# A change to a kernel

A Trainium2 kernel in Tile. Each change is traced through the code before it is run; then its result is given, and at the end why.

## The inputs

From the reference program:

~~~python
D_MODEL = 1024
BATCH = 1
SEQ = 2048
DEPTH = 1
CHUNK = 64
N_META = 16
D_CONV = D_MODEL // 2
N_SB_HEADS = 8
SB_HEAD_DIM = 64
D_SB = N_SB_HEADS * SB_HEAD_DIM
D_MIX = D_CONV + D_SB
CONV_WIDTH = 31
Q_BLOCK = 128
D_IN_PROJ = 3 * D_CONV + 4 * D_SB
RMS_EPS = 1e-6
LN_EPS = 1e-5
kernel_name = "hymba_conformer_stickbreaking_trunk"
_drawn_inputs = setup_inputs
def setup_inputs(seed: int = 0) -> dict:
    key = jax.random.key(seed)
    ks = jax.random.split(key, 12)
    f32 = jnp.float32
    nrm = lambda k, shape, s: jax.random.normal(k, shape, f32) * s
    return {
        "x": nrm(ks[0], (BATCH, SEQ, D_MODEL), 1.0),
        "meta_tokens": nrm(ks[1], (N_META, D_MODEL), 1.0),
        "pre_norm_g": 1.0 + nrm(ks[2], (DEPTH, D_MODEL), 0.02),
        "post_norm_g": 1.0 + nrm(ks[3], (DEPTH, D_MODEL), 0.02),
        "w_in": nrm(ks[4], (DEPTH, D_MODEL, D_IN_PROJ), D_MODEL ** -0.5),
        "conv_w": nrm(ks[5], (DEPTH, CONV_WIDTH, D_CONV), CONV_WIDTH ** -0.5),
        "conv_b": nrm(ks[6], (DEPTH, D_CONV), 0.02),
        "conv_ln_g": 1.0 + nrm(ks[7], (DEPTH, D_CONV), 0.02),
        "conv_ln_b": nrm(ks[8], (DEPTH, D_CONV), 0.02),
        "w_pw2": nrm(ks[9], (DEPTH, D_CONV, D_CONV), D_CONV ** -0.5),
        "b_pw2": nrm(ks[10], (DEPTH, D_CONV), 0.02),
        "w_out": nrm(ks[11], (DEPTH, D_MIX, D_MODEL), D_MIX ** -0.5),
    }
def setup_inputs(seed=0):
    import zlib
    import numpy as np
    out = dict(_drawn_inputs(seed))
    spreads = {}
    factors = {'post_norm_g': 4.248,
     'conv_b': 3.023,
     'conv_ln_g': 4.783,
     'conv_ln_b': 5.923,
     'b_pw2': 3.341}
    for name, (base, spread) in spreads.items():
        noise = np.random.default_rng([zlib.crc32(name.encode()), seed]).standard_normal(out[name].shape)
        drawn = base * np.exp(spread * noise) if base else spread * noise
        out[name] = __import__('jax').numpy.asarray(drawn.astype(out[name].dtype))
    for name, factor in factors.items():
        out[name] = (out[name] * factor).astype(out[name].dtype)
    return out
~~~

## The kernel

This version passes the check below. Parts that the changes do not touch are left out, as marked.

~~~python
from collections import deque
from contextlib import ExitStack
import numpy as np
import concourse.bass as bass
import concourse.tile as tile
from concourse import mybir
from concourse._compat import with_exitstack
from concourse.masks import make_identity
F32 = mybir.dt.float32
F32R = mybir.dt.float32r
BF16 = mybir.dt.bfloat16
AF = mybir.ActivationFunctionType
ALU = mybir.AluOpType
PSUM = bass.MemoryType.PSUM
DRAM = bass.MemoryType.DRAM
P = 128
D = 1024
KD = D // P
SEQ = 2048
NM = 16
TC = 512
NCH = SEQ // TC
NTB = TC // P
CC = 512
NJ = CC // P
NH = 8
HD = 64
CW = 31
HIST = CW - 1
NPROJ = 3584
OC = 256
MS = NM + 1
SCALE = HD ** -0.5
EV, WB, RAWS, PR, EHL = 6, 4, 2, 9, 4
APART = (), (), (2, 3), (1, 2, 3)
LAGS, LEAD = 1.5, 0.2
TAP, APART_TAP = 0.67, 1.25
EARLY = 6
LAG = 3
WINDOW = 10.0
BANKS = {"mm": 2, "T": 4, "av": 1, "cv": 1}
G_A, G_B, G_CG, G_Q, G_K, G_V, G_SG = (4 * i for i in range(7))
def slab_keys():
    for g in range(NPROJ // P):
        for k in range(0, KD, 4):
            yield "w_in", g * P, P, k
    for j in range(NJ):
        yield "w_pw2", j * P, P, 0
    for n in range(0, D, OC):
        for k in range(0, KD, 2):
            yield "w_out", n, OC, k
SHARES = (29.8, 172.7), (73.1, 217.8), (116.0, 217.8), (160.4, 138.3)
def extent(ap):
    return ap.offset, ap.offset + sum((n - 1) * abs(d) for d, n in list(ap.ap)[1:])
class Clock:
    def __init__(self):
        self.ready, self.used, self.free, self.rings, self.bufs = {}, {}, {}, {}, {}
        self.dma = 0.0
        self.soon = []
    def writers(self, ap, before=None):
        return [e for e in self.soon if e.touches(e.outs, ap) and (not before or e.n < before)]
    def readers(self, ap):
        return [e for e in self.soon if e.touches(e.ins, ap)]
    def at(self, ap, before=None):
        late = self.writers(ap, before)
        if late:
            return max(e.at() for e in late) + 1.5
        parts = self.ready.get(ap.name)
        if not parts:
            return 0.0
        lo, hi = extent(ap)
        hit = [t for o, t in parts.items() if lo <= o <= hi]
        return max(hit or parts.values())
    def take(self, tag, bufs, name):
        ring = self.rings.setdefault(tag, deque())
        self.bufs[tag] = bufs
        if len(ring) == bufs:
            self.free[name] = self.used.get(ring.popleft(), 0.0)
        ring.append(name)
    def oldest(self, tag, bufs):
        ring = self.rings.get(tag, ())
        return ring[0] if len(ring) == bufs else None
    def next_free(self, tag, n=1):
        ring = self.rings.get(tag, ())
        late = [0.0]
        for name in list(ring)[: max(0, n - (self.bufs.get(tag, n) - len(ring)))]:
            late.append(self.used.get(name, 0.0))
            late += [e.at() + 1.5 for e in self.soon if name in e.names]
        return max(late)
class Later:
    count = 0
    def __init__(self, clock, what, ins, outs, engine, date, room):
        self.clock, self.what, self.ins, self.outs = clock, what, ins, outs
        self.engine, self.date, self.room = engine, date, room
        Later.count += 1
        self.n = Later.count
        self.names = {getattr(a, "name", a) for a in (*ins, *outs)}
    @staticmethod
    def touches(mine, ap):
        for m in mine:
            if isinstance(m, str) or isinstance(ap, str):
                if m == ap:
                    return True
            elif m.name == ap.name:
                (a, b), (c, d) = extent(m), extent(ap)
                if a <= d and c <= b:
                    return True
        return False
    def at(self):
        t = max([self.date] + [self.clock.at(a, self.n) for a in self.ins])
        if self.room:
            t = max(t, self.clock.next_free(self.room))
        return t
class Engine:
    def __init__(self, clock, engine, cost, wait, run):
        self.clock, self.engine, self.cost, self.wait, self.run = clock, engine, cost, wait, run
        self.now = self.work = 0.0
        self.gap = None
    def __getattr__(self, name):
        call = getattr(self.engine, name)
        def issue(out, *args, **kw):
            c = self.clock
            outs = [out] + [kw[k] for k in ("accum_out",) if k in kw]
            ins = [a for a in (*args, *kw.values()) if hasattr(a, "ap")]
# ... lines 125 to 130 left out
            near = [a for a in ins if a.space != DRAM]
            when = max([c.at(a) for a in near] + [c.free.get(out.name, 0.0)]) + self.wait
            if self.gap:
                self.gap(when)
            n = max(int(np.prod(a.shape[1:])) for a in (out, *args) if hasattr(a, "shape"))
            busy, late = self.cost(name, n, kw)
            start = max(self.now, when)
            self.now = start + busy
            self.work += busy
            done = self.now + late
            if name == "dma_start":
                size = 4 * int(np.prod(out.shape))
                c.dma = max(c.dma, start + 1.6) + size / 370e3
                done = c.dma + 0.7
            for a in outs:
                c.ready.setdefault(a.name, {})[a.offset] = done
            for a in (*outs, *near):
                c.used[a.name] = max(c.used.get(a.name, 0.0), done)
            return call(out, *args, **kw)
        return issue
def pe_cost(name, n, kw):
    return max(4.5e-3 + n * 4.41e-4, 0.108 if n >= 64 else 0.06), 0.19
def dve_cost(name, n, kw):
    if "scan" in name:
        return 0.06 + 2.21e-3 * n, 0.085
    return (0.06 if name == "tensor_tensor" else 0.125) + 1.055e-3 * n, 0.085
def act_cost(name, n, kw):
    extra = sum(hasattr(kw.get(k), "ap") for k in ("scale", "bias")) * 0.08
    return 0.07 + 8.33e-4 * n + extra + (0.15 if "accum_out" in kw else 0.0), 0.1
def pool_cost(name, n, kw):
    if "dma" in name:
        return 0.575, 0.0
    if name == "tensor_tensor":
        return (0.52 if n <= 8 else 0.05 + 2.34e-3 * n), 0.06
    return 0.12 + 9e-4 * n, 0.06
def sp_cost(name, n, kw):
    return 0.42, 0.0
class Stream:
    def __init__(self, pieces, engine):
        self.pieces, self.engine, self.done = pieces, engine, 0.0
        self.need = next(pieces, None)
    def at(self):
        return self.need() if self.need else float("inf")
    def go(self):
        before = self.engine.work
        self.need = next(self.pieces, None)
        self.done += self.engine.work - before
@with_exitstack
def trunk(ctx: ExitStack, tc: tile.TileContext, x, meta, cpack, post_g, wpack, out):
    nc = tc.nc
    w_in, w_pw2, w_out = "w_in", "w_pw2", "w_out"
    clock = Clock()
    soon = clock.soon
    def run(e):
        if e in soon:
            soon.remove(e)
            e.what()
    def force(mark):
        for e in clock.writers(mark):
            run(e)
    def when(what, ins, outs=(), engine=None, date=0.0, tag=None):
        soon.append(Later(clock, what, ins, outs, engine, date, tag))
    pe = Engine(clock, nc.tensor, pe_cost, 0.15, run)
    dve = Engine(clock, nc.vector, dve_cost, 0.04, run)
    act = Engine(clock, nc.scalar, act_cost, 0.04, run)
    pool = Engine(clock, nc.gpsimd, pool_cost, 0.04, run)
    sp = Engine(clock, nc.sync, sp_cost, 0.0, run)
    def in_us(t, what, ins=(), outs=()):
        when(what, ins, outs, date=pe.now + t)
    slab_at = {key: wpack[i] for i, key in enumerate(slab_keys())}
    const = ctx.enter_context(tc.tile_pool(name="const", bufs=1))
    sb = ctx.enter_context(tc.tile_pool(name="sb", bufs=1))
    ps = ctx.enter_context(tc.tile_pool(name="ps", bufs=1, space=PSUM))
    dr = ctx.enter_context(tc.tile_pool(name="dr", bufs=1, space=DRAM))
    hold = set()
    def room(tag, bufs):
        while True:
            old = clock.oldest(tag, bufs)
            assert old not in hold, old
            late = [e for e in soon if old in e.names]
            if not late:
                return
            run(late[0])
    def T(tag, shape, bufs, dt=F32):
        room(tag, bufs)
        t = sb.tile(shape, dt, tag=tag, name=tag, bufs=bufs)
        clock.take(tag, bufs, t.name)
        return t
    def PT(tag, shape):
        bufs = BANKS[tag]
        room(tag, bufs)
        t = ps.tile(shape, F32, tag=tag, name=tag, bufs=bufs)
        clock.take(tag, bufs, t.name)
        return t
    def need(*aps, tag=None, given=None, evs=0):
        def at():
            if given and not given():
                return 1e6
            t = max([clock.at(a) for a in aps] + [0.0])
            if tag:
                t = max(t, clock.next_free(tag))
            if evs:
                t = max(t, clock.next_free("ev", evs) - 1.0)
            return t + 0.1
        return at
    ident = const.tile([P, P], F32, name="ident")
    make_identity(nc, ident)
    cp = const.tile([P, NJ * CW + KD + 4 * NJ], F32, name="cp")
    cw = cp[:, 0 : NJ * CW].rearrange("p (j w) -> p j w", w=CW)
    o = NJ * CW
    preg = cp[:, o : o + KD]
    o += KD
    convb = cp[:, o : o + NJ]
    lng = cp[:, o + NJ : o + 2 * NJ]
    lnb = cp[:, o + 2 * NJ : o + 3 * NJ]
    bpw = cp[:, o + 3 * NJ : o + 4 * NJ]
    nhalf = const.tile([P, 1], F32, name="nhalf")
    nc.gpsimd.memset(nhalf, -0.5)
    tri = const.tile([P, TC], F32, name="tri")
    nc.gpsimd.memset(tri, 0.0)
    one = nc.gpsimd.to_reg(1.0)
    nc.gpsimd.affine_select(
        tri[:, TC - P :], tri[:, TC - P :], pattern=[[-1, P]], compare_op=ALU.is_gt, fill=one,
        base=0, channel_multiplier=1,
    )
    vcol = [const.tile([P, NJ, NTB], F32, name=f"vcol{i}") for i in range(2)]
    zcol = const.tile([P, 1], F32, name="zcol")
    nc.gpsimd.memset(zcol, 0.0)
    vm = const.tile([P, 2, NJ, P], F32R, name="vm")
    km = const.tile([P, 2, NJ, 2 * NM], F32R, name="km")
    zt = const.tile([P, TC], F32, name="zt")
    cm = const.tile([P, NTB, NH, MS], F32, name="cm")
    sgm = const.tile([P, NTB, NH, MS], F32, name="sgm")
    ct = [const.tile([P, HIST + TC], F32, name=f"ct{j}") for j in range(NJ)]
    def clear():
        for j in range(NJ):
            nc.gpsimd.memset(ct[j][:, 0 : HIST - NM], 0.0)
        nc.gpsimd.memset(km.bitcast(F32), 0.0)
        nc.gpsimd.memset(vm.bitcast(F32), 0.0)
        nc.gpsimd.memset(cm, 0.0)
        nc.gpsimd.memset(sgm, 0.0)
    kscr = dr.tile([NH, 2, HD, NM + SEQ], F32, name="kscr")
    qscr = dr.tile([NJ, 2, P, NM + SEQ], F32, name="qscr")
    vscr = dr.tile([NJ, NM + SEQ, 2 * P], F32, name="vscr")
    sscr = dr.tile([NCH, NJ, P, TC], F32, name="sscr")
    gscr = dr.tile([NCH, NJ, P, TC], F32, name="gscr")
# ... lines 277 to 279 left out
    def step():
        for e in list(soon):
            if e in soon and e.at() <= pe.now + LEAD and (
                e.engine is None or e.engine.now <= pe.now + LAGS
            ):
                run(e)
        while taps and dve.now + TAP <= pe.now + LAGS:
            tap()
        while taps_apart and pool.now + APART_TAP <= pe.now + LAGS:
            tap_apart()
    def tap():
        if next(taps[0], None) is None:
            taps.popleft()
    def tap_apart():
        if next(taps_apart[0], None) is None:
            taps_apart.popleft()
    def fill_gap(when):
        dve.gap = None
        while taps and dve.now + TAP <= when:
            tap()
        dve.gap = fill_gap
    dve.gap = fill_gap
    def rstd_of(acc, n, eps, rows=P, cols=1):
        v = T("st1", [P, cols], 4)
        pool.tensor_scalar(v[:rows], acc[:rows], 1.0 / n, eps, op0=ALU.mult, op1=ALU.add)
        r = T("st2", [P, cols], 8)
        pool.tensor_tensor(
            r[:rows], v[:rows], nhalf[:rows].to_broadcast([rows, cols]), op=ALU.pow
        )
        return r
    def ev():
        return T("ev", [P, 1 + NM + TC], EV)[:, : NM + TC]
    def sumsq(t, rows=P):
        junk = T("ev", [P, D], EV, BF16)
        acc = T("st0", [P, 1], 4)
        act.activation(junk[:rows], t, AF.Square, accum_out=acc[:rows])
        return acc
    def split(y, hi, lo, eng=pool, then=None):
        def high():
            act.activation(hi, y, AF.Copy)
            when(low, [hi, y], [lo])
        def low():
            eng.tensor_tensor(lo, y, hi.bitcast(F32), op=ALU.subtract)
            if then:
                then()
        when(high, [y], [hi, lo])
    def finish_off(pieces):
        while True:
            try:
                next(pieces)
            except StopIteration as e:
                return e.value
    def specs():
        def cols(g):
            for j in range(NJ):
                yield w_in, (g + j) * P, P, 0, KD
        def proj_specs(c):
            for j in range(NJ):
                yield w_in, (G_B + j) * P, P, 0, KD
                yield w_in, (G_A + j) * P, P, 0, KD
            yield from cols(G_K)
            yield from cols(G_V)
            yield from cols(G_Q)
        def out_specs(k0, k1):
            for n in range(0, D, OC):
                yield w_out, n, OC, k0, k1
        def chunk(c):
            yield from cols(G_SG)
            if c > 0:
                yield from out_specs(0, KD)
            yield from cols(G_CG)
            for j in range(NJ):
                yield w_pw2, j * P, P, 0, NJ
            yield from proj_specs(c + 1) if c + 1 < NCH else out_specs(0, KD - 1)
# ... lines 354 to 363 left out
    wscr = dr.tile([len(again), P, 2, 4 * P], F32, name="wscr")
    place = {key: wscr[i] for i, key in enumerate(again)}
    order = []
    there = set()
    for turn, (w, n0, cols, ka, kb) in specs():
        step_k = 4 * P // cols
        for k0 in range(ka, kb, step_k):
            key = w, n0, cols, k0
            n = (min(k0 + step_k, kb) - k0) * cols
            kept, save = key in there, key not in there and key in place and turn > 0
            if save:
                there.add(key)
            order.append((key, n, kept, save))
    todo_w = deque(order)
    whole = [key for key, n, kept, save in order if not kept]
    at = {key: i for i, key in enumerate(slab_keys())}
    todo_raw = deque(zip(whole[::2], whole[1::2]))
    raws, ready, held, tags = deque(), deque(), [], deque()
    def load_raw():
        while todo_raw and len(raws) < RAWS:
            a, b = todo_raw.popleft()
            assert at[b] == at[a] + 1
            raw = T("wr", [P, 2, 4 * P], RAWS)
            sp.dma_start(raw, wpack[at[a] : at[a] + 2].rearrange("i p n -> p i n"))
            raws.append([raw, 0])
    def prepare(most=WB):
        while most and todo_w:
            if tags.count("w") < WB:
                tag, bufs = "w", WB
            elif not (raws or todo_raw) and tags.count("wr") < RAWS:
                tag, bufs = "wr", RAWS
            else:
                return
            tags.append(tag)
            most -= 1
            key, n, kept, save = todo_w.popleft()
            both = T(tag, [P, 2, 4 * P], bufs, F32R)[:, :, :n]
            if kept:
                sp.dma_start(both.bitcast(F32), place[key][:, :, :n])
            else:
                if not raws:
                    load_raw()
                raw, i = raws[0]
                def keep_it(key=key, both=both):
                    when(
                        lambda: pool.dma_start(place[key], both.bitcast(F32)), [both[:, 1]]
                    )
                split(raw[:, i], both[:, 0], both[:, 1], then=keep_it if save else None)
                raws[0][1] += 1
                if i:
                    raws.popleft()
                    in_us(2.0, load_raw)
            ready.append(
                (key, [both[:, i].rearrange("p (k n) -> p k n", n=key[2]) for i in range(2)])
            )
    def release():
        held.pop()
        tags.popleft()
        prepare()
    def weights(w, n0, cols=P, ka=0, kb=KD):
        parts = []
        for k0 in range(ka, kb, 4 * P // cols):
            if not ready:
                prepare()
            key, both = ready.popleft()
            held.append(key)
            assert key == (w, n0, cols, k0)
            parts.append(both)
        return parts
    def mm3(w, mh, ml, nk, n, last=True, given=None):
        pt = None
        for k0 in range(0, nk, 2):
            ks = range(k0, k0 + 2)
            if given:
                yield need(given=lambda: given(k0 + 1))
            yield need(
                *(t for k in ks for t in (*w[k // 4], mh(k), ml(k))),
                tag=None if pt is not None else "mm",
# ... lines 442 to 452 left out
    def segs(c, with_meta):
        if c == 0 and with_meta:
            h = (NM + TC) // 2
            return [(0, h), (h, h)]
        return [(NM, TC)]
    def new_u():
        u_now[:] = [T(n, [P, KD, NM + TC], 1, F32R) for n in ("uh", "ul")]
    def load_meta():
        m = T("q2", [P, D], 2)[:NM]
        sp.dma_start(m, meta)
        sp.dma_start(cp, cpack)
        return m
    def meta_norm(m):
        r = rstd_of(sumsq(m, NM), D, 1e-6, NM)
        dve.tensor_scalar(m, m, r[:NM], None, op0=ALU.mult)
    def meta_in(m):
        uh, ul = u_now
        yield need(m, tag="T")
# ... lines 471 to 481 left out
    def tok():
        return T("tok", [P, 2, D], 2)
    def load_in(c, half):
        t = tok()
        for b in range(2):
            t0 = c * TC + (2 * half + b) * P
            sp.dma_start(t[:, b], x[t0 : t0 + P, :])
            xs[c, 2 * half + b] = t[:, b]
        for b in range(2):
            norm_in(c, 2 * half + b)
    def norm_in(c, tb):
        t = xs[c, tb]
        def measure():
            acc = sumsq(t)
            when(lambda: rate(acc), [acc])
        def rate(acc):
            r = rstd_of(acc, D, 1e-6)
            when(lambda: scale(r), [r, t], [t])
        def scale(r):
            dve.tensor_scalar(t, t, r, None, op0=ALU.mult)
            keep["scaled", c, tb] = True
        when(measure, [t], tag="ev")
# ... lines 504 to 509 left out
        yield need(given=lambda: all(("scaled", c, tb) in keep for tb in range(NTB)))
# ... lines 511 to 523 left out
    def proj(c, g, evac, with_meta):
        yield need(given=lambda: ("turned", c) in keep and (c or "meta" in keep))
        w = weights(w_in, g * P)
        uh, ul = u_now
        for o, n in segs(c, with_meta):
            pt = yield from mm3(
                w, lambda k: uh[:, k, o : o + n], lambda k: ul[:, k, o : o + n], KD, n,
                o + n == NM + TC,
                (lambda k: k < keep["turned", c]) if keep["turned", c] < KD else None,
            )
            evac(pt, o, n)
# ... lines 535 to 538 left out
            def ev_qk(pt, o, n):
                if not hilo:
                    hilo.extend(T("ehl", [P, NM + TC], EHL, F32R) for _ in range(2))
                hi, lo = hilo
                act.activation(hi[:, o : o + n], pt, AF.Copy)
                dve.tensor_tensor(
                    lo[:, o : o + n], pt, hi[:, o : o + n].bitcast(F32), op=ALU.subtract
                )
# ... lines 547 to 568 left out
    def meta_scores(j, hi, lo):
        pt = PT("T", [P, TC])
        zp = pt[: 2 * NM]
        pe.matmul(zp, km[:, 0, j, :], hi[:, NM:], start=True, stop=False)
        pe.matmul(zp, km[:, 0, j, :], lo[:, NM:], start=False, stop=False)
        pe.matmul(zp, km[:, 1, j, :], hi[:, NM:], start=False, stop=True)
        act.activation(zt[2 * j * NM : 2 * (j + 1) * NM], zp, AF.Copy)
    def in_proj(c):
        base = HIST - NM
        for j in range(NJ):
            sgb = []
            def ev_b(pt, o, n):
                if not sgb:
                    sgb.append(T("ehl", [P, NM + TC], EHL))
                act.activation(sgb[0][:, o : o + n], pt, AF.Sigmoid)
            def ev_a(pt, o, n):
                if c > 0:
                    dve.tensor_copy(ct[j][:, 0:HIST], ct[j][:, TC : TC + HIST])
                dve.tensor_tensor(
                    ct[j][:, base + o : base + o + n], pt, sgb[0][:, o : o + n], op=ALU.mult
                )
            yield from proj(c, G_B + j, ev_b, True)
            yield from proj(c, G_A + j, ev_a, True)
            if j in APART[c]:
                taps_apart.append(conv_apart(c, j))
            else:
                taps.append(conv(c, j))
        yield from qk_proj(c, G_K, kscr, True)
        yield from values(c)
        yield from qk_proj(c, G_Q, qscr, False)
    def values(c):
        for j in range(NJ):
            vts = []
            def ev_v(pt, o, n):
                if not vts:
                    vt = T("ev", [P, 1 + NM + TC], EV)
                    vts.append(vt)
                    if c == 0:
                        pool.memset(vt[:, 0:1], 0.0)
                    else:
                        pool.tensor_copy(
                            vt[:, NM : NM + 1], vcol[(c - 1) % 2][:, j, NTB - 1 :]
                        )
                act.activation(vts[0][:, 1 + o : 1 + o + n], pt, AF.Copy)
            yield from proj(c, G_V + j, ev_v, True)
            def differences(vt, j):
                o = 0 if c == 0 else NM
                dv = T("ev", [P, 1 + NM + TC], EV)[:, : NM + TC]
                pool.tensor_tensor(
                    dv[:, o:], vt[:, o : NM + TC], vt[:, o + 1 :], op=ALU.subtract
                )
                pool.tensor_copy(vcol[c % 2][:, j], vt[:, NM + P :: P])
                when(lambda: turn(dv, j, P, NM, NTB), [dv], ["v"], tag="T")
                if c == 0:
                    when(lambda: turn(dv, j, NM, 0, 1), [dv], ["v"], tag="T")
            def turn(dv, j, rows, t0, nb):
                pt = PT("T", [P, NTB, P])[:rows, :nb]
                for b in range(nb):
                    pe.transpose(pt[:, b], dv[:, t0 + b * rows : t0 + (b + 1) * rows], ident)
                for b in range(0, nb, 2):
                    n = min(2, nb - b)
                    part = T("mixs", [P, 2, 4, HD], 8, F32R)[:rows, 0:n]
                    hi, lo = part[:, :, 0::3, :], part[:, :, 1:3, :]
                    d = pt[:, b : b + n].rearrange("p b (h d) -> p b h d", d=HD)
                    act.activation(hi, d, AF.Copy)
                    dve.tensor_tensor(lo, d, hi.bitcast(F32), op=ALU.subtract)
                    row = c * TC + t0 + b * rows
                    when(
                        lambda row=row, n=n, part=part: sp.dma_start(
                            vscr[j, row : row + n * rows, :].rearrange(
                                "(b p) d -> p b d", p=rows
                            ),
                            part.rearrange("p b k d -> p b (k d)").bitcast(F32),
# ... lines 642 to 647 left out
    def meta_k():
        force("k")
        for e in range(2):
            rows = slice(e * HD, (e + 1) * HD)
            for i in range(2):
                sp.dma_start(
                    km[rows, i, :, e * NM : (e + 1) * NM].bitcast(F32),
                    kscr[e::2, i, :, 0:NM].rearrange("j d s -> d j s"),
                )
    def meta_v():
        force("v")
        for h in range(NH):
            e, j = h % 2, h // 2
            rows = slice(e * HD, (e + 1) * HD)
            for i in range(2):
                blk = (0 if i == 0 else 1) if e == 0 else (3 if i == 0 else 2)
                sp.dma_start(
                    vm[h * NM : (h + 1) * NM, i, j, rows].bitcast(F32),
                    vscr[j, 0:NM, blk * HD : (blk + 1) * HD],
                )
    def sb_gate(c):
        for j in range(NJ):
            def ev_g(pt, o, n):
                sg = ev()[:, :TC]
                act.activation(sg, pt, AF.Sigmoid)
                dve.tensor_tensor(sg, pt, sg, op=ALU.mult)
                when(lambda j=j: sp.dma_start(gscr[c, j], sg), [sg], ["g"])
            yield from proj(c, G_SG + j, ev_g, False)
    parts = []
    keep = {("z", -1): True}
    def conv(c, j):
        acc = T("acc", [P, TC], 4)
        run = PT("cv", [P, TC])
        dve.tensor_scalar(
            run, ct[j][:, 0:TC], cw[:, j, 0:1], convb[:, j : j + 1], op0=ALU.mult, op1=ALU.add
        )
        for w in range(1, CW):
            yield True
            dve.scalar_tensor_tensor(
                acc if w == CW - 1 else run,
# ... lines 688 to 690 left out
    def conv_apart(c, j):
        acc = T("acc", [P, TC], 4)
        def product(w):
            pd = T("pd", [P, TC], 2)
            act.activation(pd, ct[j][:, w : w + TC], AF.Copy, scale=cw[:, j, w : w + 1])
            return pd
# ... lines 697 to 700 left out
        for w in range(1, CW):
            yield True
            this, pd = pd, w + 1 < CW and product(w + 1)
            pool.tensor_tensor(acc, acc, this, op=ALU.add)
        accs[c][j] = acc
    def conv_norm(c, accs, sw, xh):
        scaled = []
        def summed():
            if len(accs) == NJ:
                return pe.now
            return max(dve.now, pool.now, pe.now) + 2.0 if taps or taps_apart else 1e6
        yield summed
        while taps:
# ... lines 714 to 716 left out
        def scale(tb, mv):
            r = rstd_of(mv[:, 1:2], 1, 1e-5)
            def times():
                dve.tensor_scalar(xh[tb], xh[tb], r, None, op0=ALU.mult)
                scaled.append(tb)
            when(times, [xh[tb], r], [xh[tb]])
        for tb in range(NTB):
            yield need(*(accs[j][:, tb * P : (tb + 1) * P] for j in range(NJ)), tag="T")
            pt = PT("T", [P, CC])
            for j in range(NJ):
                pe.transpose(
# ... lines 728 to 734 left out
            when(lambda tb=tb, mv=mv: scale(tb, mv), [mv])
        yield need(given=lambda: len(scaled) == NTB)
        for j in range(NJ):
            yield need(*xh, tag="T", evs=1)
            pt = PT("T", [P, TC])
            for tb in range(NTB):
                pe.transpose(
                    pt[:, tb * P : (tb + 1) * P], xh[tb][:, j * P : (j + 1) * P], ident
                )
            g, b = lng[:, j : j + 1], lnb[:, j : j + 1]
            sg, y = ev()[:, :TC], accs[j]
            act.activation(sg, pt, AF.Sigmoid, scale=g, bias=b)
            act.activation(y, pt, AF.Identity, scale=g, bias=b)
            hi = T("mixs", [P, TC], 8, F32R)
            lo = T("mixs", [P, TC], 8, F32R)
            def swish(y, sg, hi, lo):
                dve.tensor_tensor(y, y, sg, op=ALU.mult)
                split(y, hi, lo)
            when(lambda a=(y, sg, hi, lo): swish(*a), [y, sg], [hi, lo])
            sw.append((hi, lo))
    def conv_gate(c, gates):
        for j in range(NJ):
            def ev_g(pt, o, n):
                act.activation(gates[j], pt, AF.Sigmoid)
                dve.tensor_tensor(gates[j], pt, gates[j], op=ALU.mult)
            yield from proj(c, G_CG + j, ev_g, False)
        keep["gates", c] = True
    def conv_out(c, sw, gates, mixc):
        yield need(given=lambda: len(sw) == NJ)
        for j in range(NJ):
            w = weights(w_pw2, j * P, P, 0, NJ)
            pt = yield from mm3(w, lambda k: sw[k][0], lambda k: sw[k][1], NJ, TC)
            y = gates[j] if j < NJ - 1 else ev()[:, :TC]
            dve.scalar_tensor_tensor(
                y, pt, bpw[:, j : j + 1], gates[j], op0=ALU.add, op1=ALU.mult
            )
            hi = T("mixc", [P, TC], 8, F32R)
            lo = T("mixc", [P, TC], 8, F32R)
            split(y, hi, lo)
            mixc.append((hi, lo))
        keep["conv", c] = True
    def load_q(c, h):
        force("q")
        q2 = T("q2", [P, 2, TC], 2, F32R)
        rows = slice(h % 2 * HD, (h % 2 + 1) * HD)
        for half in range(2):
            sp.dma_start(
                q2[half * HD : (half + 1) * HD].bitcast(F32),
                qscr[h // 2, :, rows, NM + c * TC : NM + (c + 1) * TC].rearrange("i p s -> p i s"),
            )
        return dict(q2=q2, prev=[None] * NTB)
    def load_k(h, kc):
        force("k")
        s0 = NM + kc * TC
        kk = T("kk", [P, TC], 2, F32R)
        sp.dma_start(
            kk.bitcast(F32), kscr[h, :, :, s0 : s0 + TC].rearrange("l d s -> (l d) s")
        )
        return kk
    def load_first(c, force=False):
        if ("first", c) not in keep and (force or (("q", c) in keep and ("z", c - 1) in keep)):
            keep["first", c] = load_q(c, 0), load_k(0, c)
    def attention(c, mixs):
        heads = {}
        def load_v(h, kc):
            if kc == c:
                force("v")
            s0, e = NM + kc * TC, h % 2
            vk = T("vk", [P, NTB, P], 2, F32R)
            sp.dma_start(
                vk.bitcast(F32),
                vscr[h // 2, s0 : s0 + TC, e * P : (e + 1) * P].rearrange(
                    "(b p) d -> p b d", p=P
                ),
            )
            return vk
        def weigh(u, r):
            h, kc, diag, kk = u["h"], u["kc"], u["diag"], u["kk"]
            hd = heads[h]
            prev = hd["prev"]
            wd = P * (r + 1) if diag else TC
            wz = max(wd, 256)
            z = PT("T", [P, TC])
            for i in range(2):
                pe.matmul(
                    z[:, :wz], hd["q2"][:, i, r * P : (r + 1) * P], kk[:, :wz],
                    start=(i == 0), stop=(i == 1),
                )
            act.activation(z[:, :wd], z[:, :wd], AF.Sigmoid, scale=-SCALE)
            pr = T("pr", [P, TC], PR)
            dve.tensor_tensor_scan(
                pr[:, :wd][:, ::-1], z[:, :wd][:, ::-1],
                tri[:, TC - wd :][:, ::-1] if diag else zcol.to_broadcast([P, TC]),
                1.0 if diag else prev[r][:, 0:1],
                op0=ALU.mult, op1=ALU.max,
            )
            prev[r] = pr
            u["a"].append(pr)
            if kc == 0:
                when(
                    lambda: pool.tensor_copy(cm[:, r, h, NM : NM + 1], pr[:, 0:1]), [pr], [cm]
                )
        def flip(u, b):
            r0 = b if u["diag"] else 0
            pt = PT("T", [P, TC])
            for r in range(r0, NTB):
                pe.transpose(
                    pt[:, r * P : (r + 1) * P], u["a"][r][:, b * P : (b + 1) * P], ident
                )
            ah = T("ah", [P, TC], 3, F32R)
            act.activation(ah[:, r0 * P :], pt[:, r0 * P :], AF.Copy)
            al = T("al", [P, TC], 3, F32R)
            dve.tensor_tensor(
                al[:, r0 * P :], pt[:, r0 * P :], ah[:, r0 * P :].bitcast(F32), op=ALU.subtract
            )
            u["at"].append((ah, al))
        def gather(u, b):
            r0 = b if u["diag"] else 0
            ah, al = u["at"][b]
            if u["diag"] and b == 0:
                heads[u["h"]]["av"] = PT("av", [P, TC])
            av = heads[u["h"]]["av"]
            first = u["diag"] and b == 0
            last = u["kc"] == 0 and b == NTB - 1
            v = u["vk"][:, b, :]
            pe.matmul(av[:, r0 * P :], v, ah[:, r0 * P :], start=first, stop=False)
            pe.matmul(av[:, r0 * P :], v, al[:, r0 * P :], start=False, stop=last)
            if last:
                finish(u["h"])
        def needs_of(u, b):
            first = u["diag"] and b == 0
            late = c == NCH - 1 and u["h"] >= EARLY and u["kc"] == 0 and b == NTB - 1
            return need(
                *u["at"][b], u["vk"], tag="av" if first else None,
                evs=2 if u["kc"] == 0 and b == NTB - 1 and not late else 0,
                given=(lambda: "s" in keep) if late else None,
            )
        def finish(h):
            m = (h % 2) * HD
            l = HD - m
            av = heads[h]["av"]
            if c == NCH - 1 and h >= EARLY:
                tmp = keep["s"]
                act.activation(tmp[m : m + HD], av[l : l + HD], AF.Copy)
                dve.tensor_tensor(
                    tmp[m : m + HD], av[m : m + HD], tmp[m : m + HD], op=ALU.add
                )
            else:
                tmp, oth = (T("ev", [P, 1 + NM + TC], EV)[m : m + HD, :TC] for _ in range(2))
                act.activation(tmp, av[l : l + HD], AF.Copy)
                act.activation(oth, av[m : m + HD], AF.Copy)
                def total():
                    pool.tensor_tensor(tmp, tmp, oth, op=ALU.add)
                    pool.dma_start(sscr[c, h // 2, m : m + HD], tmp)
                    keep["total", c, h] = True
                when(total, [tmp, oth], [tmp, "s"])
            del heads[h]
        order = [(h, kc) for h in range(NH) for kc in range(c, -1, -1)]
        load_first(c, True)
        heads[0], kk = keep["first", c]
        done = None
        flips = deque()
        pend = []
        fin = None
        for i in range(len(order) + 1):
            u = None
            if i < len(order):
                h, kc = order[i]
                u = dict(h=h, kc=kc, diag=kc == c, kk=kk, a=[], at=[])
                if i + 1 < len(order):
                    if order[i + 1][0] != h:
                        heads[h + 1] = load_q(c, h + 1)
                    kk = load_k(*order[i + 1])
            for b in range(NTB if u else len(flips)):
                if b == 1 and not u and c == NCH - 1:
                    fin = meta_keys(c, EARLY, NH, mixs)
                    next(fin)
                if u:
                    yield need(heads[u["h"]]["q2"], u["kk"], tag="T")
                    weigh(u, b)
                if len(pend) >= LAG:
                    yield needs_of(*pend[0])
                    gather(*pend.pop(0))
                if u and b == NTB - 1:
                    u["vk"] = load_v(u["h"], u["kc"])
                if flips and (b or not u or flips[0][0] is not done):
                    f = flips.popleft()
                    yield need(*f[0]["a"], tag="T")
                    flip(*f)
                    pend.append(f)
            if u:
                flips.extend((u, b) for b in range(NTB))
            if i == len(order) - 1:
                keep["z", c] = True
                load_first(c + 1)
            if i == 1:
                force(zt)
                yield need(zt, tag="T")
                pt = PT("T", [P, NTB, NH, NM])
                for r in range(NTB):
                    pe.transpose(
                        pt[:, r].rearrange("p h s -> p (h s)"), zt[:, r * P : (r + 1) * P], ident
                    )
                dve.tensor_copy(sgm[:, :, :, 0:NM], pt)
                pool.memset(sgm[:, :, :, NM:], 0.0)
                if c == 0:
                    in_us(15.0, meta_v, outs=[vm])
            done = u
        for p in pend:
            yield needs_of(*p)
            gather(*p)
        if fin:
            yield from fin
    def meta_keys(c, h0, h1, mixs):
        hs = slice(h0, h1)
        part = h1 - h0 < NH
        if h0 == 0:
            yield need(
                given=lambda: all(("total", c, h) in keep for h in range(h1))
                and (c < NCH - 1 or ("conv", c) in keep)
            )
        force("v")
        bm = ev()[:, :TC].rearrange("p (b h s) -> p b h s", b=NTB, h=NH)
        hold.add(bm.name)
        if part:
            pool.memset(bm, 0.0)
        zm = sgm[:, :, hs, 0:NM]
        act.activation(zm, zm, AF.Sigmoid, scale=-SCALE)
        for r in range(NTB):
            fl = lambda t: t[:, r, hs].rearrange("p h s -> p (h s)")[:, ::-1]
            dve.tensor_tensor_scan(
                fl(sgm), fl(sgm), fl(cm), 0.0, op0=ALU.mult, op1=ALU.max
            )
        when(lambda: pool.tensor_copy(bm[:, :, hs], zm), [sgm], [bm])
        given = {}
        force("s")
        force("g")
        def bring(j):
            sp.dma_start(given[j][1], sscr[c, j])
            sp.dma_start(given[j][0], gscr[c, j])
            when(lambda: rest(j), [given[j][1], vcol[c % 2]], [given[j][1]])
        def rest(j):
            sr = given[j][1]
            s4 = sr.rearrange("p (b t) -> p b t", t=P)
            pool.tensor_tensor(
                s4, s4, vcol[c % 2][:, j].unsqueeze(2).to_broadcast([P, NTB, P]), op=ALU.add
            )
        def fetch(j):
            given[j] = [ev()[:, :TC] for _ in range(2)]
            hold.update(t.name for t in given[j])
            bring(j)
        js = range(h0 // 2, h1 // 2)
        if not part:
            both = [tok().rearrange("p j (i t) -> p j i t", i=2) for _ in range(2)]
            for j in js:
                given[j] = [both[j // 2][:, j % 2, i] for i in range(2)]
                in_us(0.8 * j, lambda j=j: bring(j), outs=[given[j][1]])
        elif not h0:
            fetch(0)
        yield need(bm, tag="T")
        if part and h0:
            given[NJ - 1] = keep["gate"], keep["s"]
            rest(NJ - 1)
        hold.remove(bm.name)
        pt = PT("T", [P, TC])
        for r in range(NTB):
            pe.transpose(
                pt[:, r * P : (r + 1) * P], bm[:, r].rearrange("p h s -> p (h s)"), ident
            )
        if part:
            ah = T("ehl", [P, TC], EHL, F32R)
            al = T("ehl", [P, TC], EHL, F32R)
        else:
            ah = T("ah", [P, TC], 3, F32R)
            al = T("al", [P, TC], 3, F32R)
        act.activation(ah, pt, AF.Copy)
        dve.tensor_tensor(al, pt, ah.bitcast(F32), op=ALU.subtract)
        for j in js:
            if j + 1 in js and j + 1 not in given:
                fetch(j + 1)
            gt, sr = given[j]
            yield need(ah, al, vm, sr, gt, tag="T")
            pj = PT("T", [P, TC])
            pe.matmul(pj, vm[:, 0, j, :], ah, start=True, stop=False)
            pe.matmul(pj, vm[:, 0, j, :], al, start=False, stop=False)
            pe.matmul(pj, vm[:, 1, j, :], ah, start=False, stop=True)
            hold.difference_update((sr.name, gt.name))
            dve.tensor_tensor(sr, pj, sr, op=ALU.add)
# ... lines 1023 to 1027 left out
            mixs.append((hi, lo))
    def out_products(w, mix, ks, half, whole=True):
        bank = None
        for i, k in enumerate(ks):
            wh, wl = (t[:, i % 2, :] for t in w[i // 2])
            if i % 2 == 0:
                nxt = [m for kk in ks[i : i + 2] for m in mix[kk]]
                yield need(wh, wl, *nxt, tag=None if bank is not None else "mm")
            if bank is None:
                bank = PT("mm", [P, 2, OC])
            for b in range(2):
                tb = 2 * half + b
                mh, ml = (t[:, tb * P : (tb + 1) * P] for t in mix[k])
                o = bank[:, b, :]
                pe.matmul(o, mh, wh, start=(i == 0 and b == 0), stop=False)
                pe.matmul(o, mh, wl, start=False, stop=False)
                pe.matmul(o, ml, wh, start=False, stop=(whole and i == len(ks) - 1 and b == 1))
            if half and (i % 2 or i == len(ks) - 1):
                release()
        return bank
    def out_part(y, c):
        yield need(given=lambda: len(mixs[c]) >= NJ - 1)
        mix = mixc[c] + mixs[c]
        for n in range(0, D, OC):
            last = n == D - OC
            w = weights(w_out, n, OC, 0, KD - 1)
            for i in range(2):
                part = out_products(w, mix, range(KD - 1), i, not last)
                if last and i == 1:
                    keep["rest"] = part
# ... lines 1058 to 1063 left out
    def out_last(y, mh, ml):
        def products(o, tb, wh, wl, start, stop):
            h, l = (t[:, tb * P : (tb + 1) * P] for t in (mh, ml))
            pe.matmul(o, h, wh, start=start, stop=False)
            pe.matmul(o, h, wl, start=False, stop=False)
            pe.matmul(o, l, wh, start=False, stop=stop)
        def square(src, acc):
            junk = T("ev", [P, TC], EV, BF16)[:, : src.shape[1]]
            act.activation(junk, src, AF.Square, accum_out=acc)
        pg = keep["pg"]
        edge = TC + OC
        def pair(i):
# ... lines 1076 to 1078 left out
            for b in range(2):
                o = PT("T", [P, TC])
                products(o, 2 * i + b, *w0, True, True)
                os[b].append(o)
                o = PT("T", [P, OC])
                products(o, 2 * i + b, *(t[:, 0:OC] for t in w1), True, True)
                os[b].append(o)
                if b == 0:
                    for e in range(2):
                        o = keep["o"][:, e]
                        products(o, 2 * i + e, *(t[:, OC:] for t in w1), False, e == 1)
                os[b].append(keep["o"][:, b])
            for b in range(2):
# ... lines 1092 to 1108 left out
            for b in range(2):
                tb = 2 * i + b
                for h in range(2):
                    xr, cols = keep["x"][:, 2 * tb + h], slice(h * TC, (h + 1) * TC)
                    dve.scalar_tensor_tensor(
                        xr, y[i][:, b, cols], rs[b], xr, op0=ALU.mult, op1=ALU.add
                    )
                    t0 = (NCH - 1) * TC + tb * P
                    sp.dma_start(out[t0 : t0 + P, cols], xr)
        pair(0)
        keep["o"] = finish_off(keep["rest"])
        pair(1)
    def out_proj(c, mixc, mixs):
        yield need(given=lambda: len(mixs) == NJ)
        mix = mixc + mixs
        y = [tok() for _ in range(2)]
        sq = T("sq", [P, NTB, D // OC], 2)
        for qn in range(D // OC):
            w = weights(w_out, qn * OC, OC)
            cols = slice(qn * OC, (qn + 1) * OC)
            for i in range(2):
                b = yield from out_products(w, mix, range(KD), i)
                t = y[i][:, :, cols]
                for tb in range(2):
                    junk = T("ev", [P, OC], EV, BF16)
                    act.activation(
                        junk, b[:, tb], AF.Square,
# ... lines 1136 to 1148 left out
        def place(n):
            i, tb = pieces[n]
            return y[tb // 2][:, tb % 2, i * 512 : i * 512 + 512]
        def fetch(n):
            i, tb = pieces[n]
            t = ev()[:, :512]
            t0 = c * TC + tb * P
            sp.dma_start(t, x[t0 : t0 + P, i * 512 : i * 512 + 512])
            when(lambda: add(n, t), [t, rates[0], place(n)], [place(n)], engine=dve)
        def rate():
            ss = T("ss", [P, NTB], 2)
            dve.tensor_reduce(ss, sq, axis=mybir.AxisListType.X, op=ALU.add)
            rates.append(rstd_of(ss, D, 1e-6, P, NTB))
            fetch(0)
            fetch(1)
# ... lines 1164 to 1178 left out
    def chain(*gens):
        for g in gens:
            yield from g
    def either(first, second):
        a, b = Stream(first, pe), Stream(second, pe)
        while a.need or b.need:
            yield lambda: min(a.at(), b.at())
            (b if b.at() <= max(pe.now, a.at()) else a).go()
    def move():
        if taps:
            tap()
        elif taps_apart:
            tap_apart()
        else:
            run(min(soon, key=lambda e: e.at()))
# ... lines 1194 to 1231 left out
        parts.append([tok() for _ in range(2)])
# ... lines 1233 to 1290 left out
def kernel(**inputs):
# ... lines 1292 to 1316 left out
    aps = {
        n: nc.dram_tensor(n, a.shape, F32, kind="ExternalInput").ap() for n, a in arrays.items()
    }
    out = nc.dram_tensor("out", (SEQ, D), F32, kind="ExternalOutput").ap()
# ... lines 1321 to 1325 left out
~~~

## The check

Each version is built for the chip and then run in the instruction-level simulator with its race detector on. The run must end, and the outputs must be finite and agree with the reference within bounds. A version can fail by a data race, a semaphore race, a deadlock, NaN or inf, wrong values, a read of memory that it has not written, or a refusal by the build. The simulator fills memory that was never written with NaN and refuses most reads of bytes that still belong to an earlier tile. Tile gives a tile its slot at its first write; tiles of one tag take their slots in the order in which the code first writes them, while other ready work may be reordered; a deadlock over slots is found when the kernel is built.

## Change 1, to the kernel above

~~~diff
--- before.py
+++ after.py
@@ -31,7 +31,7 @@
 OC = 256
 MS = NM + 1
 SCALE = HD ** -0.5
-EV, WB, RAWS, PR, EHL = 6, 4, 2, 9, 4
+EV, WB, RAWS, PR, EHL = 5, 4, 2, 8, 4
 APART = (), (), (2, 3), (1, 2, 3)
 LAGS, LEAD = 1.5, 0.2
 TAP, APART_TAP = 0.67, 1.25
@@ -222,13 +222,13 @@
         t = ps.tile(shape, F32, tag=tag, name=tag, bufs=bufs)
         clock.take(tag, bufs, t.name)
         return t
-    def need(*aps, tag=None, given=None, evs=0):
+    def need(*aps, tag=None, n=1, given=None, evs=0):
         def at():
             if given and not given():
                 return 1e6
             t = max([clock.at(a) for a in aps] + [0.0])
             if tag:
-                t = max(t, clock.next_free(tag))
+                t = max(t, clock.next_free(tag, n))
             if evs:
                 t = max(t, clock.next_free("ev", evs) - 1.0)
             return t + 0.1
@@ -786,10 +786,11 @@
     def load_k(h, kc):
         force("k")
         s0 = NM + kc * TC
-        kk = T("kk", [P, TC], 2, F32R)
+        kk = T("kk", [P, 2, TC], 2, F32R)
         sp.dma_start(
-            kk.bitcast(F32), kscr[h, :, :, s0 : s0 + TC].rearrange("l d s -> (l d) s")
+            kk[:, 0].bitcast(F32), kscr[h, :, :, s0 : s0 + TC].rearrange("l d s -> (l d) s")
         )
+        sp.dma_start(kk[HD:, 1].bitcast(F32), kscr[h, 0, :, s0 : s0 + TC])
         return kk
     def load_first(c, force=False):
         if ("first", c) not in keep and (force or (("q", c) in keep and ("z", c - 1) in keep)):
@@ -808,18 +809,29 @@
                 ),
             )
             return vk
-        def weigh(u, r):
-            h, kc, diag, kk = u["h"], u["kc"], u["diag"], u["kk"]
-            hd = heads[h]
-            prev = hd["prev"]
-            wd = P * (r + 1) if diag else TC
-            wz = max(wd, 256)
-            z = PT("T", [P, TC])
-            for i in range(2):
+        def scores(u, r0):
+            q2, kk = heads[u["h"]]["q2"], u["kk"]
+            out = []
+            for r in (r0, r0 + 1):
+                wd = P * (r + 1) if u["diag"] else TC
+                wz = max(wd, 256)
+                z = PT("T", [P, TC])
                 pe.matmul(
-                    z[:, :wz], hd["q2"][:, i, r * P : (r + 1) * P], kk[:, :wz],
-                    start=(i == 0), stop=(i == 1),
-                )
+                    z[:, :wz], q2[:, 0, r * P : (r + 1) * P], kk[:, 0, :wz],
+                    start=True, stop=False,
+                )
+                out.append((z, wd, wz))
+            for e, (z, wd, wz) in enumerate(out):
+                rows, r = slice(e * HD, (e + 1) * HD), r0 + e
+                pe.matmul(
+                    z[:, :wz], q2[rows, 1, r * P : (r + 1) * P], kk[rows, e, :wz],
+                    start=False, stop=True,
+                )
+            for e, (z, wd, wz) in enumerate(out):
+                weigh(u, r0 + e, z, wd)
+        def weigh(u, r, z, wd):
+            h, kc, diag = u["h"], u["kc"], u["diag"]
+            prev = heads[h]["prev"]
             act.activation(z[:, :wd], z[:, :wd], AF.Sigmoid, scale=-SCALE)
             pr = T("pr", [P, TC], PR)
             dve.tensor_tensor_scan(
@@ -910,14 +922,20 @@
                     fin = meta_keys(c, EARLY, NH, mixs)
                     next(fin)
                 if u:
-                    yield need(heads[u["h"]]["q2"], u["kk"], tag="T")
-                    weigh(u, b)
+                    if flips and flips[0][0] is not done:
+                        f = flips.popleft()
+                        yield need(*f[0]["a"], tag="T")
+                        flip(*f)
+                        pend.append(f)
+                    if b % 2 == 0:
+                        yield need(heads[u["h"]]["q2"], u["kk"], tag="T", n=2)
+                        scores(u, b)
                 if len(pend) >= LAG:
                     yield needs_of(*pend[0])
                     gather(*pend.pop(0))
                 if u and b == NTB - 1:
                     u["vk"] = load_v(u["h"], u["kc"])
-                if flips and (b or not u or flips[0][0] is not done):
+                if flips and (b or not u):
                     f = flips.popleft()
                     yield need(*f[0]["a"], tag="T")
                     flip(*f)
~~~

### Trace

**Step 1. The hunks.**
- H1: `EV` 6→5 (tag "ev"), `PR` 9→8 (tag "pr").
- H2: `need` gains `n=1`, passed to `clock.next_free(tag, n)`.
- H3: `kk` becomes `[P, 2, TC]`; a second DMA fills `kk[HD:, 1]` from `kscr[h, 0]`.
- H4: new `scores(u, r0)` takes two "T" PSUM tiles and issues four matmuls, the last two with 64-row operands; `weigh` receives `z, wd`.
- H5: in the `b` loop a leftover flip runs before `scores`; `scores` runs at b = 0, 2; the late flip condition becomes `b or not u`.

**Step 2. H2.** `next_free` already has the parameter `n=1`, and the value only feeds the Python clock estimate. No instruction changes from it, only the estimate by which the streams are interleaved.

**Step 3. H3: are all read bytes of `kk` written?**
- `kk[:, 0]`: partitions 0-63 hold `kscr[h, 0]`, 64-127 hold `kscr[h, 1]` (`"l d s -> (l d) s"`).
- `kk[HD:, 1]`: shape [64, 512] from `kscr[h, 0, :, s0 : s0 + TC]`, also [64, 512].
- `kk[0:64, 1]` is never written.
- Reads: `kk[:, 0, :wz]`, and `kk[rows, e, :wz]`, which is `kk[0:64, 0]` for e = 0 and `kk[64:128, 1]` for e = 1. The unwritten quarter is not among them.
- Both DMAs follow `force("k")`, and the second reads a subset of the first's source range.

**Step 4. H4: values.** `load_q` writes the same head rows into both partition halves, with `q2[:, i]` the two parts of the split. The writer of `kscr` and `qscr` is partly left out (qk_proj); call index 0 "h" and index 1 "l".
- Before: q0·(k0 + k1) + q1·(k0 + k1).
- After: the first matmul gives q0·k0 + q0·k1; the second gives q1·k0, from partitions 0-63 (e = 0) or 64-127 (e = 1).
- The dropped term is q1·k1. Both index-1 parts are residues `pt - hi`, and `meta_scores` already forms only three products. Taking index 0 as hi, as `km[:, 0]` is used twice there, the dropped term is lo·lo, second order in the rounding residue.
- Widths on the diagonal unit: r = 0..3 gives wd 128, 256, 384, 512 and wz 256, 256, 384, 512, each at most 512 fp32. `weigh(u, r0 + e, z, wd)` still appends to `u["a"]` in order 0, 1, 2, 3.

**Step 5. H4: banks and row tiles.** Do the two 64-row matmuls collide? Order on TensorE: A (128 rows, start, z0), B (128 rows, start, z1), C (rows 0-63, z0), D (rows 64-127, z1). The Trainium skill, "PSUM — Partial Sum Buffer", states that different row tiles must not write one bank at the same time. C and D are the different row tiles, and `z = PT("T", [P, TC])` stands inside the `r` loop, so they write two live tiles of 2 KiB each, two banks. The same page has `first_mm` clear bits only in its own bank, so B leaves the bits of z0 set and C accumulates over `:wz`. A and C share z0 but A occupies all rows, C's among them, and matmuls start and complete in program order by that page. Both operands of D start at partition 64, output at partition 0, matching the tile-position rule in the Trainium skill, "TensorE: Matmul & The Clock Gate". After D the next TensorE instruction is a full-height matmul or transpose into a different tile. Two "T" tiles of four are taken with no `yield` between allocation and `weigh`, so the readers of each are emitted before any later "T" tile.

**Step 6. H5 with PR = 8: is a `pr` slot retaken before its readers?** Number the `pr` tiles: unit i makes 4i..4i+3. Tile n reuses the slot of n−8. `flip(u, b)` reads `u["a"][r]` for r0..3.
- Unit 0: scores at b = 0, 2 make pr0-3; `flips` is empty; four entries are added afterwards.
- Unit 1: `done` is unit 0. b = 0: `flips[0][0] is done`, no early flip; pr4, pr5; late flip blocked as b = 0. b = 1, 2, 3: late flips (u0,0), (u0,1), (u0,2); pr6, pr7 at b = 2. (u0,3) remains.
- Unit 2: `done` is unit 1, `flips[0][0]` is unit 0, so the early flip (u0,3) runs before `scores` writes pr8, pr9 into the slots of pr0, pr1. All readers of unit 0 are emitted by then. At b = 2, pr10, pr11 take pr2, pr3.
- Every middle unit repeats this: unit i−2's last flip precedes tile 4i.
- `prev[r]` belongs to unit i−1, four tiles back, still live. The deferred `cm` copy names `pr` in `ins`, and `room` runs it before the slot is reassigned.
- Last trip, `u = None`: `len(flips)` is 1 + 4 = 5, and `not u` flips all five.
- Nine slots were needed before because `weigh(u, 0)` preceded the leftover flip; the moved flip accounts for eight.

**Step 7. H5: "ah"/"al" (3 slots), "vk" (2 slots).** The early flip now comes before that trip's gather. Does a fourth `ah` go live?
- Unit 1: `pend` is 1, 2 after b = 1, 2; at b = 3 it is 2 < `LAG`, no gather; `vk(u1)` loads; flip makes it 3.
- Unit 2, b = 0: early flip (u0,3) runs first. `T("ah", [P, TC], 3, F32R)` allocates the fourth `ah` while (u0,0), (u0,1), (u0,2) are all still in `pend`, with no gather emitted. In the passing code the gather of (u0,0) came before this flip.
- `room("ah", 3)` sees only entries of `soon`; `pend` is a plain list, so nothing is forced and the assert on `hold` does not fire.
- So ah3 needs the slot of ah0, which frees only after `gather(u0, 0)`; that gather is emitted after flip(u0,3) and `scores(u2, 0)`.

**Step 8. Does this close into a cycle?** The question is whether gather(u0,0) depends on the write of ah3.
- Its inputs are ah0, al0, `vk(u0)` and the "av" tile; ah0 and al0 are written, and none derives from ah3.
- Between them on TensorE stand the transposes of flip(u0,3) into a "T" tile and the four score matmuls into two more. Counting this stream alone, these three "T" slots were last held by z7, flip(u0,1)'s and flip(u0,2)'s tiles from unit 1, whose readers are all emitted earlier and wait on nothing later.
- TensorE thus reaches the gather without ah3; the copy into ah3 and the subtract into al3 wait for it, then proceed. The sigmoids and scans of pr8, pr9 sit behind them but the gather needs neither.
- `pend` runs 4→3 at b = 0, then gather-before-flip at b = 1..3 (3→2→3), so each unit repeats this one overdraft. A yield between flip and gather lets another stream take "T" tiles: a tile four allocations later needs flip(u0,3)'s bank, read by the blocked copy, but the gather needs no "T" tile and ready work may be reordered ahead, if the lines left out do not fix the order on TensorE. For c = 0 the gathered item may be a `first` needing "av" (1 bank): (u1,0) is gathered at b = 0 of unit 3 in steady state, after (u0,3) and its `finish` at unit 2, b = 3; those copies are emitted earlier.
- `vk(u2)` loads at b = 3 after gather(u0,3), freeing `vk(u0)`'s slot.

**Step 9. H1: EV = 5, space.** Per partition: `kk` +2×2048, "pr" −2048, "ev" −one slot of at least 2116 bytes; the net is below zero. `meta_keys` holds `bm` plus two fetched tiles, then up to four after `hold.remove(bm.name)`; `assert old not in hold` fires if the ring wraps onto a held tile. With four held of five, whether a further "ev" allocation is free depends on interleaving, decided by merge lines that are left out.

**Step 10. Weighing.** No fault is certain. Possible, in order: the `hold` assert under EV = 5, then a slot deadlock from the fourth `ah`. The riskiest new access, D into z1 beside C into z0, is closed by `z = PT("T", [P, TC])` per `r`. The forecast is a pass, with moderate confidence.

Verdict before the run: it passes the check (chance of passing: 60 in 100).

### Result

The version deadlocked.

~~~text
DeadlockException: Deadlock detected!
Tile ah_1958 (needed by I-1959, InstActivation from kernel.py::149) is waiting for a slot of tag 'ah' (without tag= or offset=, a tile's tag is its name) of pool 'sb' (bufs=3); all of that tag's slots are held by ah_1796, ah_1866, ah_1885.
Tile T_2025 (needed by I-2026, InstMatmult from kernel.py::149) is waiting for a slot of tag 'T' (without tag= or offset=, a tile's tag is its name) of pool 'ps' (bufs=4); all of that tag's slots are held by T_1956, T_1962, T_2001, T_2023.
Tile wr_2090 (needed by I-2091, InstDMACopy from kernel.py::149) is waiting for a slot of tag 'wr' (without tag= or offset=, a tile's tag is its name) of pool 'sb' (bufs=2); all of that tag's slots are held by wr_1879, wr_1981.
If the tiles on a line above must be live at the same time, raise bufs= for their tag or give some of them another tag.
  line 1339, in kernel: with tile.TileContext(nc) as tc:
~~~

## Trying a fix

Step 7 found it: ah_1958 is the fourth `ah` while `pend` holds three. Step 8's release fails: T_2025, likely a score tile, waits behind T_1956, likely the flip's bank that the blocked copy reads; the gather is emitted later. Gathering before the early flip needs no extra slot.

~~~diff
--- before.py
+++ after.py
@@ -922,4 +922,7 @@
                     fin = meta_keys(c, EARLY, NH, mixs)
                     next(fin)
+                if len(pend) >= LAG:
+                    yield needs_of(*pend[0])
+                    gather(*pend.pop(0))
                 if u:
                     if flips and flips[0][0] is not done:
@@ -931,7 +934,4 @@
                         yield need(heads[u["h"]]["q2"], u["kk"], tag="T", n=2)
                         scores(u, b)
-                if len(pend) >= LAG:
-                    yield needs_of(*pend[0])
-                    gather(*pend.pop(0))
                 if u and b == NTB - 1:
                     u["vk"] = load_v(u["h"], u["kc"])
~~~

Each trip now gathers before either flip, so `pend` goes 3, 2, 3 and, counting `attention` alone, no flip takes a fourth `ah` or `al`. The gather of (u0,3) still precedes `load_v` for u2, and the early flip still precedes pr8. The first build reached the scheduler without a `hold` assert, but the new order shifts the merge of streams over five "ev" slots. That and the unseen numeric bound are the remaining risks. Chance of passing: 82 in 100.

The patched version passed the check.

The pass confirms that gathering before the flip cures the fault for the check; the patched version was not run on a chip. The gather loses its place after `scores` at b = 0 and 2; only at b = 2 does a late flip follow it there. Only b = 0 has an early flip, so the move at b = 2 was not proven necessary. More `ah` and `al` slots would be another place, at 4096 bytes per partition for one more each; that was not tried.

## Why change 1 failed

The rule comes from the code and the message: a slot that `flip` takes with `T("ah", [P, TC], 3, F32R)` frees only after `gather`, its last reader. If a fourth `ah` is asked for before that reader is emitted and `tc.manual_schedule` fixes each engine's order, as here, the reader cannot be ordered ahead of the TensorE work written before it. In the original kernel the gather stood before the flip, so three slots sufficed.

On a chip. The build stops while the instructions are being ordered, so no program exists and nothing reaches a chip.

The trace in hindsight. Step 7 found the fault: "allocates the fourth `ah` while (u0,0), (u0,1), (u0,2) are all still in `pend`". Step 8 dismissed it: "the gather needs no "T" tile and ready work may be reordered ahead." It assumed, without checking, that the gather would be placed ahead of TensorE work waiting for "T". That reordering is not allowed here: the kernel traces its work inside `tc.manual_schedule` with all five engines listed, so each engine issues in the order written.

The printed code showed the risk. The blocked copy pins one of the four banks in `BANKS`. `scores` takes two more before the gather is emitted, and two `yield` lines let other streams take "T". Step 8's "TensorE thus reaches the gather without ah3" was therefore false as a certainty. Its claim that the "T" slots the scores need were last held by tiles "whose readers are all emitted earlier and wait on nothing later" was made counting this stream alone, and does not carry over to the merged streams if T_2025 is a score tile: the message has it waiting for a slot while T_1956, likely the flip's own bank, is among the four holders. Which code made T_1962 and T_2001 is not shown.

The `hold` assert of step 9, ranked first in step 10, was not the failure: the patched version passes with `EV` at 5.

To carry over. When a change moves the producer of a tile ahead of the reader that frees its slot in a software-pipelined Tile loop, count the live tiles of each tag in emission order. If the count exceeds `bufs` before the freeing reader is emitted and `tc.manual_schedule` fixes the engines' order, treat it as a likely slot deadlock and do not count on reordering to escape it.
